# Weight-stream staging for the output projection, first weight load, and order of the first gate projection

A Trainium2 kernel in Tile, reviewed for correctness before it was run.

## The reference

~~~python
import math
import jax, jax.numpy as jnp
from jax import lax
import numpy as np
D_MODEL = 2048
BATCH = 1
SEQ = 512
DEPTH = 1
D_MIX = D_MODEL
A_HEADS = 8
A_QK_DIM = 64
A_V_DIM = 2 * A_QK_DIM
A_WIDTH = A_HEADS * A_V_DIM
B_HEADS = 8
B_LAT = 256
B_V_DIM = 128
B_WIDTH = B_HEADS * B_V_DIM
IDX_HEADS = 16
IDX_DIM = 64
TOPK_MAX = 256
N_BUCKETS = 32
MAX_DISTANCE = 128
N_BIAS_HEADS = A_HEADS + B_HEADS
Q_BLOCK = 128
EPS = 1e-6
IN_SIZES = (
    2 * A_HEADS * A_QK_DIM,
    2 * A_HEADS * A_QK_DIM,
    A_HEADS * A_V_DIM,
    A_WIDTH,
    B_HEADS * B_LAT,
    B_LAT,
    B_WIDTH,
    IDX_HEADS * IDX_DIM,
    IDX_DIM,
    IDX_HEADS,
)
N_IN = 2 * A_HEADS * A_QK_DIM * 2 + A_HEADS * A_V_DIM + A_WIDTH + B_HEADS * B_LAT + B_LAT + B_WIDTH + IDX_HEADS * IDX_DIM + IDX_DIM + IDX_HEADS
kernel_name = "hymba_diff_dsa_hybrid_layer"
def _split_points():
    pts, acc = [], 0
    for s in IN_SIZES[:-1]:
        acc += s
        pts.append(acc)
    return pts
def rmsnorm(x, g):
    xf = x.astype(jnp.float32)
    y = xf * lax.rsqrt(jnp.mean(xf * xf, axis=-1, keepdims=True) + EPS)
    return (y * g.astype(jnp.float32)).astype(x.dtype)
def t5_bucket(dist):
    n = jnp.maximum(dist, 0)
    max_exact = N_BUCKETS // 2
    nf = jnp.maximum(n, 1).astype(jnp.float32)
    large = max_exact + (jnp.log(nf / max_exact) / math.log(MAX_DISTANCE / max_exact)
                         * (N_BUCKETS - max_exact)).astype(jnp.int32)
    large = jnp.minimum(large, N_BUCKETS - 1)
    return jnp.where(n < max_exact, n, large)
def diff_attention(q, k, v, bias_tab, lam, sub_g, lam_init):
    B, T = q.shape[0], q.shape[1]
    scale = A_QK_DIM ** -0.5
    pos = jnp.arange(T)
    neg = jnp.finfo(jnp.float32).min
    def block(i):
        q0 = i * Q_BLOCK
        qb = lax.dynamic_slice_in_dim(q, q0, Q_BLOCK, axis=1)
        tq = q0 + jnp.arange(Q_BLOCK)
        dist = tq[:, None] - pos[None, :]
        bias = jnp.transpose(bias_tab[t5_bucket(dist)], (2, 0, 1))
        logits = jnp.einsum('btchd,bschd->bchts', qb, k).astype(jnp.float32) * scale + bias
        logits = jnp.where(dist >= 0, logits, neg)
        p = jax.nn.softmax(logits, axis=-1)
        a = p[:, 0] - lam * p[:, 1]
        return jnp.einsum('bhts,bshd->bthd', a.astype(v.dtype), v)
    o = lax.map(block, jnp.arange(T // Q_BLOCK))
    o = jnp.transpose(o, (1, 0, 2, 3, 4)).reshape(B, T, A_HEADS, A_V_DIM)
    return rmsnorm(o, sub_g) * (1.0 - lam_init)
def dsa_attention(q, ckv, iq, ik, iw, bias_tab, w_uv):
    B, T = q.shape[0], q.shape[1]
    S = ckv.shape[1]
    topk = min(TOPK_MAX, S // 4)
    scale = B_LAT ** -0.5
    idx_scale = IDX_DIM ** -0.5
    head_w_scale = IDX_HEADS ** -0.5
    pos = jnp.arange(S)
    neg = jnp.finfo(jnp.float32).min
    gather = jax.vmap(lambda c, s: c[s])
    def block(i):
        q0 = i * Q_BLOCK
        qb = lax.dynamic_slice_in_dim(q, q0, Q_BLOCK, axis=1)
        iqb = lax.dynamic_slice_in_dim(iq, q0, Q_BLOCK, axis=1)
        iwb = lax.dynamic_slice_in_dim(iw, q0, Q_BLOCK, axis=1)
        tq = q0 + jnp.arange(Q_BLOCK)
        rel = jax.nn.relu(jnp.einsum('bthd,bsd->bths', iqb, ik).astype(jnp.float32) * idx_scale)
        score = jnp.einsum('bths,bth->bts', rel, iwb.astype(jnp.float32) * head_w_scale)
        score = jnp.where(pos[None, None, :] <= tq[None, :, None], score, neg)
        _, sel = lax.top_k(score, topk)
        valid = sel <= tq[None, :, None]
        kv_sel = gather(ckv, sel)
        bias = bias_tab[t5_bucket(tq[None, :, None] - sel)]
        logits = (jnp.einsum('bthc,btkc->bhtk', qb, kv_sel).astype(jnp.float32) * scale
                  + jnp.transpose(bias, (0, 3, 1, 2)))
        logits = jnp.where(valid[:, None], logits, neg)
        p = jax.nn.softmax(logits, axis=-1)
        o_lat = jnp.einsum('bhtk,btkc->bthc', p.astype(kv_sel.dtype), kv_sel)
        return jnp.einsum('bthc,hcd->bthd', o_lat, w_uv)
    o = lax.map(block, jnp.arange(T // Q_BLOCK))
    return jnp.transpose(o, (1, 0, 2, 3, 4)).reshape(B, T, B_HEADS, B_V_DIM)
def setup_inputs(seed: int = 0) -> dict:
    key = jax.random.key(seed)
    ks = jax.random.split(key, 16)
    f32 = jnp.float32
    nrm = lambda k, shape, s: (jax.random.normal(k, shape, f32) * s)
    return {
        "x": nrm(ks[0], (BATCH, SEQ, D_MODEL), 1.0),
        "norm_pre_g": 1.0 + nrm(ks[1], (DEPTH, D_MODEL), 0.02),
        "w_in": nrm(ks[2], (DEPTH, D_MODEL, N_IN), D_MODEL ** -0.5),
        "lambda_q1": nrm(ks[3], (DEPTH, A_QK_DIM), 0.1),
        "lambda_k1": nrm(ks[4], (DEPTH, A_QK_DIM), 0.1),
        "lambda_q2": nrm(ks[5], (DEPTH, A_QK_DIM), 0.1),
        "lambda_k2": nrm(ks[6], (DEPTH, A_QK_DIM), 0.1),
        "subln_g": 1.0 + nrm(ks[7], (DEPTH, A_V_DIM), 0.02),
        "kv_norm_g": 1.0 + nrm(ks[8], (DEPTH, B_LAT), 0.02),
        "idx_k_norm_g": 1.0 + nrm(ks[9], (DEPTH, IDX_DIM), 0.02),
        "w_uv": nrm(ks[10], (DEPTH, B_HEADS, B_LAT, B_V_DIM), B_LAT ** -0.5),
        "rel_bias": nrm(ks[11], (N_BUCKETS, N_BIAS_HEADS), 0.1),
        "w_out": nrm(ks[12], (DEPTH, D_MIX, D_MODEL), D_MIX ** -0.5),
        "norm_post_g": 1.0 + nrm(ks[13], (DEPTH, D_MODEL), 0.02),
    }
def reference(x, norm_pre_g, w_in, lambda_q1, lambda_k1, lambda_q2, lambda_k2, subln_g,
              kv_norm_g, idx_k_norm_g, w_uv, rel_bias, w_out, norm_post_g):
    B, T, _ = x.shape
    pts = _split_points()
    bias_a = rel_bias[:, :A_HEADS]
    bias_b = rel_bias[:, A_HEADS:]
    for l in range(DEPTH):
        lam_init = 0.8 - 0.6 * math.exp(-0.3 * l)
        h = rmsnorm(x, norm_pre_g[l])
        proj = jnp.einsum('btd,dn->btn', h, w_in[l])
        qa, ka, va, za, qb, ckv, zb, iq, ik, iw = jnp.split(proj, pts, axis=-1)
        lam = (jnp.exp(jnp.sum(lambda_q1[l].astype(jnp.float32) * lambda_k1[l].astype(jnp.float32)))
               - jnp.exp(jnp.sum(lambda_q2[l].astype(jnp.float32) * lambda_k2[l].astype(jnp.float32)))
               + lam_init)
        o_a = diff_attention(qa.reshape(B, T, 2, A_HEADS, A_QK_DIM),
                             ka.reshape(B, T, 2, A_HEADS, A_QK_DIM),
                             va.reshape(B, T, A_HEADS, A_V_DIM),
                             bias_a, lam, subln_g[l], lam_init)
        o_a = o_a.reshape(B, T, A_WIDTH) * jax.nn.silu(za)
        o_b = dsa_attention(qb.reshape(B, T, B_HEADS, B_LAT),
                            rmsnorm(ckv, kv_norm_g[l]),
                            iq.reshape(B, T, IDX_HEADS, IDX_DIM),
                            rmsnorm(ik, idx_k_norm_g[l]),
                            iw, bias_b, w_uv[l])
        o_b = o_b.reshape(B, T, B_WIDTH) * jax.nn.silu(zb)
        y = jnp.einsum('btm,md->btd', jnp.concatenate([o_a, o_b], axis=-1), w_out[l])
        x = x + rmsnorm(y, norm_post_g[l])
    return x
_drawn_inputs = setup_inputs
def setup_inputs(seed=0):
    import zlib
    import numpy as np
    out = dict(_drawn_inputs(seed))
    spreads = {}
    factors = {'lambda_q1': 2.949,
     'lambda_q2': 8.0,
     'subln_g': 3.86,
     'kv_norm_g': 8.0,
     'idx_k_norm_g': 4.453,
     'norm_post_g': 3.92}
    for name, (base, spread) in spreads.items():
        noise = np.random.default_rng([zlib.crc32(name.encode()), seed]).standard_normal(out[name].shape)
        drawn = base * np.exp(spread * noise) if base else spread * noise
        out[name] = __import__('jax').numpy.asarray(drawn.astype(out[name].dtype))
    for name, factor in factors.items():
        out[name] = (out[name] * factor).astype(out[name].dtype)
    return out
~~~

## The kernel before

This version passed the check below.

~~~python
import math
import numpy as np
from concourse import bass, mybir
from concourse.masks import make_identity
F32 = mybir.dt.float32
F32R = mybir.dt.float32r
AF = mybir.ActivationFunctionType
OP = mybir.AluOpType
PSUM = bass.MemoryType.PSUM
DRAM = bass.MemoryType.DRAM
T = 512
D = 2048
KT = 16
H = 8
EPS = 1e-6
NB = 32
MAXD = 128
BIG = 3.4028234663852886e38
TOPK = 128
LEAD = 600
CUTS = ((0, 1), (1, 3), (3, 6), (6, 9), (9, 12), (12, 14), (14, 16))
CK = 336
def hybrid_layer(tc, xT, xn, wck, wT, wva, wuv, wo, vecs, gpost, lams, relb, oneh, out):
    nc = tc.nc
    from contextlib import ExitStack
    with ExitStack() as st:
        S = st.enter_context(tc.tile_pool(name="s", bufs=1))
        P = st.enter_context(tc.tile_pool(name="p", bufs=1, space=PSUM))
        DR = st.enter_context(tc.tile_pool(name="d", bufs=1, space=DRAM))
        def proj_bank():
            return P.tile([128, 512], F32, name="pj", bufs=3)
        def lg_bank():
            return P.tile([128, 512], F32, name="lg", bufs=2)
        def tr_bank():
            return P.tile([128, 512], F32, name="tr", bufs=2)
        def av_bank():
            return P.tile([128, 512], F32, name="av", bufs=1)
        def tmp(name="tq", bufs=2):
            return S.tile([128, 512], F32, name=name, bufs=bufs)
        def bcast(ap, n):
            return bass.AP(tensor=ap.tensor, offset=ap.offset, ap=[[0, 128], [1, n]])
        units = []
        def unit(ap, shape):
            units.append((ap, shape))
        for a, b in CUTS:
            unit(wck[:, a * CK:b * CK], (b - a, CK))
        for u in [8] + [x for m in range(8) for x in (m, 9 + m)] + list(range(17, 24)):
            for hf in range(2):
                unit(wT[u, hf], (8, 128))
        nxt = 24
        for p in range(2):
            for kq in range(8):
                unit(wva[p, kq], (2, 512))
        for _ in range(16):
            for hf in range(2):
                unit(wT[nxt, hf], (8, 128))
            nxt += 1
        for pr in range(4):
            unit(wuv[pr], (2, 256))
            for _ in range(4):
                for hf in range(2):
                    unit(wT[nxt, hf], (8, 128))
                nxt += 1
        plain = len(units)
        B11, B12, B21, B22, T1, T2, T3, T4 = range(8)
        tw = {(p, f, u): DR.tile([128, 1024], F32, name=f"tw{p}{f}{u}")
              for p in range(2) for f in (T1, T2, T3, T4) for u in range(4)}
        ORDER = [[(B11, u) for u in range(4)] + [(f, u) for f in (T4, B21) for u in range(3)] + [(T4, 3), (B21, 3)]
                 + [(f, u) for f in (T1, T2, T3, B22) for u in range(4)],
                 [(f, u) for f in (B11, T2, T3, T4, T1, B22, B21) for u in range(4)]]
        for p in range(2):
            for f, u in ORDER[p]:
                unit(wo[p, f, u] if f < 4 else tw[p, f, u], (2, 512))
        stage, ready, flags = {}, {}, {"begin": None, "limit": plain + 2}
        pos = {"load": 0, "split": 0, "use": 0}
        def lead():
            b = flags["begin"]
            return 0 if b is None else max(0, min(LEAD, tc.cur_priority - b))
        ring = [("wf", 2)] * 2
        def load_to(n):
            while pos["load"] < min(n, len(units), flags["limit"]):
                i = pos["load"]
                ap, shp = units[i]
                c = shp[0] * shp[1]
                if flags["begin"] is None:
                    nm, bf = "qk", 4
                else:
                    nm, bf = ring[0]
                    ring.append(ring.pop(0))
                with tc.high_priority(lead()):
                    if nm == "e":
                        stage[i] = [S.tile([128, 512], F32, name=nm, bufs=bf) for _ in range(2)]
                    else:
                        stage[i] = [S.tile([128, 1024], F32, name=nm, bufs=bf)[:, :c]]
                    m = c // len(stage[i])
                    for q, t in enumerate(stage[i]):
                        nc.sync.dma_start(t, ap[:, q * m:(q + 1) * m] if m < c else ap)
                pos["load"] += 1
        def combine(p, u):
            def add(dst, src):
                nc.gpsimd.dma_start(tw[p, dst, u], wo[p, src, u] if src < 4 else tw[p, src, u], accum_op=OP.add,
                                    max_dma_last_dim=1024)
            for dst, src in ((T1, B11), (T3, B12), (T2, B11), (T4, B21)):
                nc.gpsimd.dma_start(tw[p, dst, u], wo[p, src, u])
            add(T1, B12)
            add(T3, B22)
            yield
            add(T2, T3)
            add(T4, T2)
            yield
        def split_to(n):
            while pos["split"] < min(n, len(units), flags["limit"]):
                i = pos["split"]
                load_to(i + 1)
                nk, n1 = units[i][1]
                t = stage.pop(i)
                if i < len(units) - 4:
                    w = [S.tile([128, 1024], F32R, name=nm, bufs=3) for nm in ("wh", "wl")]
                    w = [[x[:, :nk * n1]] for x in w]
                else:
                    k0 = 2 * (i - len(units) + 4)
                    w = [[S.tile([128, 512], F32R, name=f"{nm}{k0 + k}") for k in range(2)] for nm in ("hh", "hl")]
                m = nk * n1 // max(len(w[0]), len(t))
                def pieces(tiles):
                    return [x[:, o:o + m] for x in tiles for o in range(0, x.shape[1], m)]
                with tc.high_priority(lead()):
                    for src, x, y in zip(pieces(t), pieces(w[0]), pieces(w[1])):
                        nc.scalar.copy(x, src)
                        nc.vector.tensor_tensor(y, src, x.bitcast(F32), op=OP.subtract)
                per = nk // len(w[0])
                ready[i] = [[x[k // per][:, k % per * n1:(k % per + 1) * n1] for k in range(nk)] for x in w]
                pos["split"] += 1
        def use(ahead=3):
            i = pos["use"]
            pos["use"] += 1
            if ahead:
                load_to(i + ahead + (3 if i >= plain else 1))
                split_to(i + ahead)
            return ready.pop(i)
        warm = S.tile([128, 1], F32, name="warm")
        nc.vector.memset(warm, 0.0)
        nc.scalar.activation(warm, warm, AF.Silu)
        idle = S.tile([128, 256], F32, name="pt2a")
        nc.vector.memset(idle, 0.0)
        pre = av_bank()
        for _ in range(4):
            nc.tensor.matmul(pre[:, :256], idle[:, :128], idle, start=True, stop=True)
        onec = S.tile([128, 1], F32, name="onec")
        nc.vector.memset(onec, 1.0)
        ident = S.tile([128, 128], F32, name="ident")
        make_identity(nc, ident)
        gp = S.tile([128, KT + 4], F32, name="gp")
        kg, ig = gp[:, KT:KT + 2], gp[:64, KT + 3:KT + 4]
        xts, hh, hl = [], [], []
        ckp = [lg_bank(), lg_bank(), proj_bank()]
        def triple(ps, a, b, x, y, k):
            nc.tensor.matmul(ps, a, x, start=(k == 0), stop=False)
            nc.tensor.matmul(ps, a, y, start=False, stop=False)
            nc.tensor.matmul(ps, b, x, start=False, stop=(k == KT - 1))
        for n, (ka, kb) in enumerate(CUTS):
            for k in range(ka, kb):
                t = S.tile([128, 512], F32, name=f"go{k}")
                nc.sync.dma_start(t, xT[k])
                xts.append(t)
                if k == 0:
                    nc.sync.dma_start(gp, vecs)
                    load_to(1)
                if k + 1 < KT and k + 1 == kb - 1:
                    load_to(n + 2)
            for k in range(ka, kb):
                a = S.tile([128, 512], F32R, name=f"hh{k}")
                b = S.tile([128, 512], F32R, name=f"hl{k}")
                nc.scalar.activation(a, xts[k], AF.Copy, scale=gp[:, k:k + 1])
                nc.vector.scalar_tensor_tensor(b, xts[k], gp[:, k:k + 1], a.bitcast(F32),
                                               op0=OP.mult, op1=OP.subtract)
                hh.append(a)
                hl.append(b)
            split_to(n + 1)
            wh, wl = use(0)
            for k in range(ka, kb):
                for u in range(3):
                    cs = slice(u * 128, min(u * 128 + 128, CK))
                    triple(ckp[u][:cs.stop - cs.start], wh[k - ka][:, cs], wl[k - ka][:, cs], hh[k], hl[k], k)
        flags["begin"] = tc.cur_priority
        mhalf = S.tile([128, 4], F32, name="mhalf")
        nc.vector.memset(mhalf, -0.5)
        def rstd(dst, ssq, n):
            nc.vector.tensor_scalar(dst, ssq, 1.0 / n, EPS, op0=OP.mult, op1=OP.add)
            flags["pool"] = nc.gpsimd.tensor_tensor(dst, dst, mhalf[:, :dst.shape[1]], op=OP.pow)
        def spread(row, bank):
            for i in range(4):
                nc.tensor.transpose(bank[:, i * 128:(i + 1) * 128], row[:, i:i + 1].to_broadcast([128, 128]), ident)
        ssx = S.tile([128, 8], F32, name="ssx")
        for i in range(4):
            for hf in range(2):
                t = S.tile([128, 1024], F32, name="v", bufs=3)
                nc.sync.dma_start(t, xn[i * 128:(i + 1) * 128, hf * 1024:(hf + 1) * 1024])
                nc.scalar.activation(t, t, AF.Square, accum_out=ssx[:, hf * 4 + i:hf * 4 + i + 1])
        rx = S.tile([128, 4], F32, name="rx")
        nc.vector.tensor_tensor(rx, ssx[:, 0:4], ssx[:, 4:8], op=OP.add)
        rstd(rx, rx, D)
        rB = S.tile([128, 512], F32, name="rB")
        bank = av_bank()
        spread(rx, bank)
        nc.scalar.copy(rB, bank)
        def proj_T(n0=0):
            ps = proj_bank()
            kk = 0
            while kk < KT:
                wh, wl = use()
                for a, b in zip(wh, wl):
                    triple(ps[:, n0:], a, b, hh[kk][:, n0:], hl[kk][:, n0:], kk)
                    kk += 1
            return ps
        def pair(name, bufs):
            return S.tile([128, 2, 512], F32R, name=name, bufs=bufs)
        def split(dst, src):
            nc.scalar.copy(dst[0], src)
            nc.vector.tensor_tensor(dst[1], src, dst[0].bitcast(F32), op=OP.subtract)
        def stacked(dst, t, c0=0):
            for g in range(2):
                r, o = slice(g * 64, g * 64 + 64), slice(64 - g * 64, 128 - g * 64)
                nc.scalar.copy(dst[r, g, c0:], t[r, c0:])
                nc.vector.tensor_tensor(dst[o, g, c0:], t[r, c0:], dst[r, g, c0:].bitcast(F32), op=OP.subtract)
        kz = S.tile([128, 2, 512], F32R, name="kz")
        for g in range(2):
            nc.gpsimd.memset(kz[64 - g * 64:128 - g * 64, g, :].bitcast(F32), 0.0)
        def dots(banks, q, k, kl, i):
            w = 128 * (i + 1)
            ts = slice(i * 128, w)
            for g in range(2):
                nc.tensor.matmul(banks[g][:, :w], q[:, g, ts], k[g][:, :w], start=True, stop=False)
            for g in range(2):
                nc.tensor.matmul(banks[g][:, :w], q[:, g, ts], kl[:, g, :w], start=False, stop=True)
        def scaled(ps, scale, n0=0):
            t = tmp()
            nc.vector.scalar_tensor_tensor(t[:, n0:], ps[:, n0:], scale, rB[:, n0:], op0=OP.mult, op1=OP.mult)
            return t
        ssq = P.tile([128, 4], F32, name="av", bufs=1)
        cks = []
        for u in range(2):
            t = S.tile([128, 512], F32, name="e", bufs=2)
            nc.vector.tensor_tensor(t, ckp[u], rB, op=OP.mult)
            cks.append(t)
        sqs = []
        for u in range(2):
            sq = tmp()
            nc.scalar.activation(sq, cks[u], AF.Square)
            sqs.append(sq)
        for i in range(4):
            for u in range(2):
                nc.tensor.matmul(ssq[:, i:i + 1], sqs[u][:, i * 128:(i + 1) * 128], onec, start=(u == 0), stop=(u == 1))
        rc = S.tile([128, 4], F32, name="rc")
        rstd(rc, ssq, 256)
        rcB = av_bank()
        spread(rc, rcB)
        ck = []
        for u in range(2):
            nc.vector.scalar_tensor_tensor(cks[u], cks[u], kg[:, u:u + 1], rcB, op0=OP.mult, op1=OP.mult)
            c = pair(f"ck{u}", 1)
            split((c[:, 0, :], c[:, 1, :]), cks[u])
            ck.append(c)
        ps = ckp[2]
        ikt = S.tile([128, 512], F32, name="strip", bufs=2)
        nc.vector.tensor_tensor(ikt[:80, :], ps[:80, :], rB[:80, :], op=OP.mult)
        sq = tmp()
        nc.scalar.activation(sq[:64, :], ikt[:64, :], AF.Square)
        ssi = P.tile([128, 4], F32, name="av", bufs=1)
        for i in range(4):
            nc.tensor.matmul(ssi[:, i:i + 1], sq[:64, i * 128:(i + 1) * 128], onec[:64, :], start=True, stop=True)
        ri = S.tile([128, 4], F32, name="ri")
        rstd(ri, ssi, 64)
        riB = av_bank()
        spread(ri, riB)
        iw = S.tile([128, 3, 16], F32, name="iw")
        pw = P.tile([128, 3, 16], F32, name="av", bufs=1)
        for i in range(3):
            nc.tensor.transpose(pw[:, i, :], ikt[64:80, (i + 1) * 128:(i + 2) * 128], ident[64:80, 64:80])
        nc.vector.tensor_scalar(iw, pw, 1.0 / 32, None, op0=OP.mult)
        ikn = S.tile([64, 512], F32, name="pt0b")
        nc.vector.scalar_tensor_tensor(ikn, ikt[:64, :], ig, riB[:64, :], op0=OP.mult, op1=OP.mult)
        ik = S.tile([128, 512], F32R, name="qk", bufs=4)
        for g in range(2):
            nc.scalar.copy(ik[g * 64:g * 64 + 64, :], ikn)
        for g in range(2):
            nc.vector.tensor_tensor(kz[g * 64:g * 64 + 64, g, :], ikn, ik[0:64, :].bitcast(F32), op=OP.subtract)
        rb = S.tile([NB, 16], F32, name="rb")
        nc.sync.dma_start(rb, relb)
        oh = S.tile([NB, 512], F32, name="pt0b")
        nc.sync.dma_start(oh, oneh)
        pb = tr_bank()
        nc.tensor.matmul(pb[:16, :], rb, oh, start=True, stop=True)
        bv = S.tile([16, 640], F32, name="v", bufs=3)
        nc.vector.memset(bv[:, 512:640], -BIG)
        nc.vector.tensor_copy(bv[:, :512], pb[:16, :])
        bd = DR.tile([16, 640], F32, name="bd")
        nc.gpsimd.dma_start(bd, bv)
        W = 768
        def strip(h):
            d = DR.tile([128, W], F32, name="table", bufs=2)
            nc.gpsimd.dma_start(bass.AP(tensor=d.tensor, offset=d.offset, ap=[[W + 1, 128], [1, 640]]),
                                bass.AP(tensor=bd.tensor, offset=bd.offset + h * 640, ap=[[0, 128], [1, 640]]))
            g = S.tile([128, 512], F32, name="strip", bufs=2)
            nc.sync.dma_start(g, d[:, 127:639])
            return g
        subg = S.tile([128, 1], F32, name="subg")
        nc.vector.tensor_scalar(subg, gp[:, KT + 2:KT + 3], 1.0 - (0.8 - 0.6 * math.exp(-0.3 * 0)), None, op0=OP.mult)
        lt = S.tile([128, 4, 64], F32, name="pt0a")
        nc.sync.dma_start(lt, bcast(lams, 256))
        nlam = S.tile([128, 2], F32, name="nlam")
        for i in range(2):
            nc.vector.tensor_tensor(lt[:, 2 * i, :], lt[:, 2 * i, :], lt[:, 2 * i + 1, :], op=OP.mult)
            nc.vector.tensor_reduce(nlam[:, i:i + 1], lt[:, 2 * i, :], axis=mybir.AxisListType.X, op=OP.add)
        nc.scalar.activation(nlam, nlam, AF.Exp)
        nc.vector.tensor_tensor(nlam[:, 0:1], nlam[:, 1:2], nlam[:, 0:1], op=OP.subtract)
        nc.vector.tensor_scalar(nlam[:, 0:1], nlam[:, 0:1], -(0.8 - 0.6 * math.exp(-0.3 * 0)), None, op0=OP.add)
        go = []
        def gate():
            m = len(go)
            ps = proj_T()
            t = tmp()
            nc.vector.tensor_tensor(t, ps, rB, op=OP.mult)
            g = S.tile([128, 512], F32, name=f"go{m}")
            nc.scalar.activation(g, t, AF.Silu)
            go.append(g)
        def select():
            for i in range(1, 4):
                flags["pool"] = nc.gpsimd.affine_select(sc[i][:, i * 128:], sc[i][:, i * 128:], [[-1, 128]], OP.is_ge, -BIG,
                                                        base=0, channel_multiplier=1)
            yield
            for rnd in range(TOPK // 8):
                for i in range(1, 4):
                    m8 = S.tile([128, 8], F32, name=f"m8{i}", bufs=2)
                    nc.vector.max(m8, sc[i])
                    nc.vector.match_replace(sc[i], m8, sc[i], -BIG)
                yield
            for i in range(1, 4):
                nc.vector.tensor_scalar(sc[i], sc[i], -BIG, -BIG, op0=OP.is_gt, op1=OP.mult)
            yield
        gate()
        sc = [None] + [S.tile([128, 128 * (i + 1)], F32, name=f"sc{i}") for i in range(1, 4)]
        for m in range(8):
            ps = proj_T(n0=128)
            t = scaled(ps, 1.0, 128)
            iq = pair("v", 3)
            stacked(iq, t, 128)
            for i in range(1, 4):
                w = 128 * (i + 1)
                banks = [lg_bank(), lg_bank()]
                dots(banks, iq, (ik, ik), kz, i)
                for g in range(2):
                    h = 2 * m + g
                    re = S.tile([128, 512], F32, name="e", bufs=2)
                    nc.scalar.activation(re[:, :w], banks[g][:, :w], AF.Relu)
                    if h == 0:
                        nc.vector.tensor_scalar(sc[i], re[:, :w], iw[:, i - 1, h:h + 1], None, op0=OP.mult)
                    else:
                        nc.vector.scalar_tensor_tensor(sc[i], re[:, :w], iw[:, i - 1, h:h + 1], sc[i],
                                                       op0=OP.mult, op1=OP.add)
            gate()
        sel = select()
        next(sel)
        while len(go) < 16:
            gate()
            next(sel)
        offs = (0, 512, 896, 1152)
        def transpose_p(a):
            pt = []
            for j in range(4):
                w = 512 - 128 * j
                bank = tr_bank()
                for i in range(j, 4):
                    nc.tensor.transpose(bank[:, (i - j) * 128:(i - j + 1) * 128], a[i][:, j * 128:(j + 1) * 128], ident)
                hi = S.tile([128, w], F32R, name=f"pt{j}a")
                lo = S.tile([128, w], F32R, name=f"pt{j}b")
                split((hi, lo), bank[:, :w])
                pt.append((hi, lo))
            return pt
        def values(pt, v, po):
            for j in range(4):
                hi, lo = pt[j]
                for n, (x, y) in enumerate(((0, hi), (0, lo), (1, hi))):
                    nc.tensor.matmul(po[:, j * 128:], v[:, x, j, :], y, start=(j == 0 and n == 0),
                                     stop=(j == 3 and n == 2))
        vh = {}
        def new_v():
            return S.tile([128, 2, 4, 128], F32R, name="v", bufs=3)
        vd = [DR.tile([128, 4, 512], F32, name=f"vd{p}") for p in range(2)]
        def project_va(p):
            banks = [[proj_bank(), proj_bank(), proj_bank(), av_bank()],
                     [lg_bank(), lg_bank(), tr_bank(), tr_bank()]][p]
            for kq in range(8):
                wh, wl = use()
                for i in range(4):
                    ts = slice(i * 128, (i + 1) * 128)
                    for k in range(2):
                        kk = kq * 2 + k
                        nc.tensor.matmul(banks[i], hh[kk][:, ts], wh[k], start=(kk == 0), stop=False)
                        nc.tensor.matmul(banks[i], hh[kk][:, ts], wl[k], start=False, stop=False)
                        nc.tensor.matmul(banks[i], hl[kk][:, ts], wh[k], start=False, stop=(kk == 15))
                if kq % 2:
                    next(sel, None)
            for i in range(4):
                t = tmp()
                nc.scalar.activation(t, banks[i], AF.Copy, scale=rx[:, i:i + 1])
                nc.scalar.dma_start(vd[p][:, i], t)
        def load_va(h):
            t = S.tile([128, 4, 128], F32, name="vr")
            nc.sync.dma_start(t, vd[h // 4][:, :, h % 4 * 128:h % 4 * 128 + 128])
            return t
        def project_vb(pr):
            wh, wl = use()
            banks = [proj_bank().rearrange("p (a c) -> p a c", a=2) for _ in range(2)]
            for i in range(4):
                o = banks[i // 2][:, i % 2, :]
                ts = slice(i * 128, (i + 1) * 128)
                for u in range(2):
                    nc.tensor.matmul(o, ck[u][:, 0, ts], wh[u], start=(u == 0 and i % 2 == 0), stop=False)
                    nc.tensor.matmul(o, ck[u][:, 0, ts], wl[u], start=False, stop=False)
                    nc.tensor.matmul(o, ck[u][:, 1, ts], wh[u], start=False, stop=(u == 1 and i % 2 == 1))
            for hd in range(2):
                v = new_v()
                cs = slice(hd * 128, (hd + 1) * 128)
                for b in range(2):
                    src = banks[b][:, :, cs]
                    split((v[:, 0, 2 * b:2 * b + 2, :], v[:, 1, 2 * b:2 * b + 2, :]), src)
                vh[2 * pr + hd] = v
        def project_qk(scale):
            ps = proj_T()
            t = scaled(ps, scale)
            q = pair("qk", 4)
            split((q[:, 0, :], q[:, 1, :]), t)
            return q
        def softmax_a(h, q, k, kl):
            g = strip(h)
            a = []
            for i in range(4):
                w = 128 * (i + 1)
                gs = g[:, 384 - 128 * i:]
                banks = [lg_bank(), lg_bank()]
                dots(banks, q, (k[:, 0, :], k[:, 1, :]), kl, i)
                e1 = S.tile([128, w], F32, name=f"a{i}")
                e2 = S.tile([128, 512], F32, name="e", bufs=2)[:, :w]
                mx = S.tile([128, 2], F32, name="mx", bufs=4)
                sm = S.tile([128, 2], F32, name="sm", bufs=4)
                for c, e in enumerate((e1, e2)):
                    nc.vector.tensor_tensor_reduce(e, banks[c][:, :w], gs, -1.0, BIG, OP.add, OP.min, mx[:, c:c + 1])
                    nc.scalar.activation(e, e, AF.Exp, bias=mx[:, c:c + 1], scale=-1.0, accum_out=sm[:, c:c + 1])
                nc.vector.reciprocal(sm, sm)
                nc.vector.tensor_scalar(mx[:, 0:1], sm[:, 1:2], nlam[:, 0:1], None, op0=OP.mult)
                nc.scalar.activation(e2, e2, AF.Copy, scale=mx[:, 0:1])
                nc.vector.scalar_tensor_tensor(e1, e1, sm[:, 0:1], e2, op0=OP.mult, op1=OP.add)
                a.append(e1)
            return a
        def head_a(h, q, k, kl):
            pt = transpose_p(softmax_a(h, q, k, kl))
            po = av_bank()
            values(pt, vh.pop(h), po)
            sq = tmp("sq", 1)
            nc.scalar.activation(sq, po, AF.Square)
            nc.vector.scalar_tensor_tensor(go[h], po, subg, go[h], op0=OP.mult, op1=OP.mult)
            ss = P.tile([128, 4], F32, name="tr", bufs=2)
            for i in range(4):
                nc.tensor.matmul(ss[:, i:i + 1], sq[:, i * 128:(i + 1) * 128], onec, start=True, stop=True)
            ro = S.tile([128, 4], F32, name="ro", bufs=2)
            rstd(ro, ss, 128)
            spread(ro, po)
            nc.vector.tensor_tensor(go[h], go[h], po, op=OP.mult)
        def head_b(h, q):
            g = strip(8 + h)
            a = []
            for i in range(4):
                w = 128 * (i + 1)
                gs = g[:, 384 - 128 * i:]
                bank = lg_bank()
                n = 0
                for u in range(2):
                    for x, y in ((0, 0), (0, 1), (1, 0)):
                        nc.tensor.matmul(bank[:, :w], q[u][:, x, i * 128:(i + 1) * 128], ck[u][:, y, :w],
                                         start=(n == 0), stop=(n == 5))
                        n += 1
                e = S.tile([128, w], F32, name=f"a{i}")
                if i:
                    nc.vector.tensor_tensor(e, gs, sc[i], op=OP.add)
                    gs = e
                mx = S.tile([128, 2], F32, name="mx", bufs=4)
                sm = S.tile([128, 2], F32, name="sm", bufs=4)
                nc.vector.tensor_tensor_reduce(e, bank[:, :w], gs, -1.0, BIG, OP.add, OP.min, mx[:, 0:1])
                nc.scalar.activation(e, e, AF.Exp, bias=mx[:, 0:1], scale=-1.0, accum_out=sm[:, 0:1])
                nc.vector.reciprocal(sm[:, 0:1], sm[:, 0:1])
                nc.vector.tensor_scalar(e, e, sm[:, 0:1], None, op0=OP.mult)
                a.append(e)
            pt = transpose_p(a)
            po = av_bank()
            values(pt, vh.pop(h), po)
            nc.vector.tensor_tensor(go[8 + h], po, go[8 + h], op=OP.mult)
        combos = (None for p in range(2) for u in range(4) for _ in combine(p, u))
        def sums():
            with tc.issue_after(flags["pool"].ins):
                next(combos)
        for p in range(2):
            project_va(p)
            if p == 0:
                vr = load_va(0)
        for h in range(8):
            next(sel, None)
            sums()
            v = new_v()
            split((v[:, 0], v[:, 1]), vr)
            vh[h] = v
            if h < 7:
                vr = load_va(h + 1)
            t = scaled(proj_T(), 0.125)
            q = pair("qk", 4)
            stacked(q, t)
            t = scaled(proj_T(), 1.0)
            k = pair("qk", 4)
            kl = kz
            for g in range(2):
                r, o = slice(g * 64, g * 64 + 64), slice(64 - g * 64, 128 - g * 64)
                nc.scalar.copy(k[r, g, :], t[r, :])
                nc.scalar.copy(k[o, g, :], t[r, :])
                nc.vector.tensor_tensor(kl[r, g, :], t[r, :], k[r, g, :].bitcast(F32), op=OP.subtract)
            next(sel, None)
            head_a(h, q, k, kl)
        for _ in sel:
            pass
        lo, up = slice(0, 256), slice(256, 512)
        pairs, F = [], {}
        def split_x(j, cs):
            if j == len(pairs):
                pairs.append([S.tile([128, 512], F32R, name=f"{nm}{j}") for nm in ("hh", "hl")])
            a, b = pairs[j]
            split((a[:, cs], b[:, cs]), go[j][:, cs])
        ring.append(("e", 2))
        def split_y(j):
            y = [S.tile([128, 512], F32R, name=f"{nm}{8 + j}") for nm in ("hl", "hh")]
            split(y, go[8 + j])
            F["a12", j], F["a22", j] = ([x[:, cs] for x in y] for cs in (lo, up))
        for h in range(8):
            if h % 2 == 0:
                project_vb(h // 2)
            sums()
            q = [project_qk(1.0 / 16), project_qk(1.0 / 16)]
            if h == 7:
                for j in range(8):
                    split_x(j, lo)
                    if j < 7:
                        split_y(j)
            head_b(h, q)
            eng = nc.gpsimd if h < 7 else nc.vector
            if h == 6:
                with tc.issue_after(flags["pool"].ins):
                    for a, b, c in ((0, 128, 1024), (256, 384, D), (384, 512, D)):
                        nc.gpsimd.dma_start(out[a:b, :c], xn[a:b, :c])
            flags["pool"] = eng.tensor_tensor(go[h][:, up], go[8 + h][:, up], go[h][:, up], op=OP.subtract)
        flags["limit"] = len(units)
        ring.append(("ck1", 1))
        split_y(7)
        split_x(7, up)
        zhome = [("qk", 4)] * 4 + [("v", 3)] * 3 + [("ck0", 1)]
        whome = [("kz", 1), ("tq", 2), ("tq", 2), ("sq", 1), ("rB", 1), ("pt0a", 1)]
        ws = []
        for nm, bf in whome:
            if nm == "kz":
                t = S.tile([128, 2, 2, 256], F32R, name=nm)
                ws += [(t[:, 0, 0], t[:, 0, 1]), (t[:, 1, 0], t[:, 1, 1])]
            else:
                t = S.tile([128, 2, 256], F32R, name=nm, bufs=bf)
                ws.append((t[:, 0], t[:, 1]))
        ws.append([S.tile([128, 256], F32R, name=nm) for nm in ("pt2a", "pt2b")])
        for j in range(8):
            if j != 7:
                split_x(j, up)
            t = S.tile([128, 512], F32, name=("pt0b", "sc3")[j % 2])
            s3 = S.tile([128, 256], F32, name=("a1", "sc1")[j % 2])
            nc.vector.tensor_tensor(t[:, up], go[j][:, up], go[j][:, lo], op=OP.add)
            nc.gpsimd.tensor_tensor(s3, t[:, up], go[8 + j][:, up], op=OP.subtract)
            nc.gpsimd.tensor_tensor(t[:, lo], t[:, up], go[8 + j][:, lo], op=OP.subtract)
            z = S.tile([128, 2, 512], F32R, name=zhome[j][0], bufs=zhome[j][1])
            split((z[:, 0, :], z[:, 1, :]), t)
            split(ws[j], s3)
            F["s4", j], F["e2", j] = ([z[:, x, cs] for x in range(2)] for cs in (lo, up))
            F["s3", j] = ws[j]
            F["a11", j], F["d1", j] = ([t[:, cs] for t in pairs[j]] for cs in (lo, up))
        banks = [proj_bank, proj_bank, proj_bank, lg_bank, lg_bank, tr_bank, tr_bank, av_bank]
        def bank():
            banks.append(banks.pop(0))
            return banks[-1]()
        def part(ps, form, i, u, w, cs=slice(0, 512)):
            wh, wl = w
            ts = slice(i * 128, (i + 1) * 128)
            for k in range(2):
                kk = 2 * u + k
                a, b = F[form, kk]
                nc.tensor.matmul(ps, a[:, ts], wh[k][:, cs], start=(kk == 0), stop=False)
                nc.tensor.matmul(ps, a[:, ts], wl[k][:, cs], start=False, stop=False)
                nc.tensor.matmul(ps, b[:, ts], wh[k][:, cs], start=False, stop=(kk == 7))
        def unit_of(ps, form, u):
            w = use()
            for i in range(2):
                part(ps[i], form, i, u, w)
        def product(form):
            ps = [bank(), bank()]
            for u in range(4):
                unit_of(ps, form, u)
            return ps
        ssy = S.tile([128, 4, 4], F32, name="ssy")
        ys = {}
        def sub(dst, a, b, eng=None):
            (eng or nc.vector).tensor_tensor(dst, a, b, op=OP.subtract)
        def square(y, i, n):
            junk = S.tile([128, 512], F32, name="a3")
            w = y.shape[1]
            nc.scalar.activation(junk[:, :w], y, AF.Square, accum_out=ssy[:, i, n:n + 1])
        def done(y, i, n, gB):
            square(y, i, n)
            nc.vector.tensor_tensor(y, y, gB, op=OP.mult)
            ys[i, n] = y
        def others(i, n):
            base = S.tile([128, 1], F32, name="base", bufs=2)
            c, d = [x for x in range(4) if x != n][1:]
            nc.vector.tensor_tensor(base, ssy[:, i, 0:1], ssy[:, i, c:c + 1], op=OP.add)
            nc.vector.tensor_tensor(base, base, ssy[:, i, d:d + 1], op=OP.add)
            nc.vector.tensor_scalar(base, base, 1.0 / D, EPS, op0=OP.mult, op1=OP.add)
            return base
        def more(dst, i, n, base):
            nc.vector.scalar_tensor_tensor(dst, ssy[:, i, n:n + 1], 1.0 / D, base, op0=OP.mult, op1=OP.add)
        def rows(i, q):
            return out[i * 128:(i + 1) * 128, q * 512:(q + 1) * 512]
        def final(i, ry, xs):
            nc.gpsimd.tensor_tensor(ry, ry, mhalf[:, 0:1], op=OP.pow)
            for q in range(4):
                y = ys[i, q]
                if xs[q] is None:
                    nc.scalar.activation(y, y, AF.Copy, scale=ry)
                    nc.gpsimd.dma_start(rows(i, q), y, accum_op=OP.add)
                    continue
                if i == 1 and q == 1:
                    t = S.tile([128, 512], F32, name="sc3")
                    nc.scalar.activation(t, y, AF.Copy, scale=ry)
                    nc.gpsimd.tensor_tensor(y, t, xs[q], op=OP.add)
                else:
                    nc.vector.scalar_tensor_tensor(y, y, ry, xs[q], op0=OP.mult, op1=OP.add)
                nc.sync.dma_start(rows(i, q), y)
        for p in range(2):
            n1, n2 = 2 * p, 2 * p + 1
            res = [S.tile([128, 512], F32, name=f"go{8 * p + j}") for j in range(8)]
            ra, rb_, rc_, rd = (res[2 * x:2 * x + 2] for x in range(4))
            gBs = []
            for n in (n1, n2):
                gB = S.tile([128, 512], F32, name="strip", bufs=2)
                nc.gpsimd.dma_start(gB, bcast(gpost[n], 512))
                gBs.append(gB)
            P1 = product("a11")
            for i in range(2):
                nc.scalar.copy(ra[i], P1[i])
            if p == 0:
                P4, P2 = [bank(), bank()], [bank(), bank()]
                for us in (range(3), range(3, 4)):
                    for ps, form in ((P4, "a22"), (P2, "a12")):
                        for u in us:
                            unit_of(ps, form, u)
                for i in range(2):
                    nc.scalar.copy(rb_[i], P4[i])
                for i in range(2):
                    nc.vector.tensor_tensor(rc_[i], P2[i], ra[i], op=OP.add)
                    done(rc_[i], i, n1, gBs[0])
                P5 = product("d1")
                for i in range(2):
                    nc.scalar.copy(rd[i], P5[i])
                P6 = product("e2")
                for i in range(2):
                    sub(ra[i], P6[i], ra[i])
                    sub(rb_[i], rb_[i], ra[i], nc.gpsimd)
                    sub(ra[i], ra[i], rd[i], nc.gpsimd)
                P7 = product("s3")
                for i in range(2):
                    nc.vector.tensor_tensor(rb_[i], P7[i], rb_[i], op=OP.add)
                    sub(rd[i], ra[i], P7[i])
                    done(rb_[i], 2 + i, n1, gBs[0])
                    done(rd[i], 2 + i, n2, gBs[1])
                P3 = product("s4")
                for i in range(2):
                    sub(ra[i], ra[i], P3[i])
                    done(ra[i], i, n2, gBs[1])
                continue
            P6 = product("e2")
            for i in range(2):
                sub(rd[i], P6[i], ra[i])
            P7 = product("s3")
            for i in range(2):
                sub(rc_[i], rd[i], P7[i])
            P4 = product("a22")
            for i in range(2):
                sub(rb_[i], P4[i], rc_[i])
                done(rb_[i], 2 + i, n1, gBs[0])
            k = S.tile([128, 2, 512], F32, name="kz")
            t = [k[:, 0], k[:, 1]] + [S.tile([128, 512], F32, name=nm, bufs=bf) for nm, bf in whome[1:5]]
            xs = {0: [None, None] + t[:2], 1: t[2:], 2: [None] * 4, 3: [None] * 4}
            for i in range(2):
                for q in range(4):
                    if xs[i][q] is not None:
                        nc.sync.dma_start(xs[i][q], xn[i * 128:(i + 1) * 128, q * 512:(q + 1) * 512])
            P5 = product("d1")
            for i in range(2):
                base = others(2 + i, n2)
                sub(rc_[i], rc_[i], P5[i])
                done(rc_[i], 2 + i, n2, gBs[1])
                ry = S.tile([128, 1], F32, name="ry", bufs=2)
                more(ry, 2 + i, n2, base)
                sub(rd[i], rd[i], P5[i])
                final(2 + i, ry, xs[2 + i])
            P3 = product("s4")
            for i in range(2):
                sub(rd[i], rd[i], P3[i])
                done(rd[i], i, n2, gBs[1])
            w = [use() for u in range(4)]
            for i in range(2):
                base = others(i, n1)
                ry = S.tile([128, 1], F32, name="ry", bufs=2)
                ys[i, n1] = ra[i]
                cuts = (0, 512) if i == 0 else (0, 256, 512)
                for a, b in zip(cuts, cuts[1:]):
                    cs = slice(a, b)
                    ps = bank()[:, cs]
                    for u in range(4):
                        part(ps, "a12", i, u, w[u], cs)
                    nc.vector.tensor_tensor(ra[i][:, cs], ps, ra[i][:, cs], op=OP.add)
                    square(ra[i][:, cs], i, n1)
                    more(ry if b == 512 else base, i, n1, base)
                    nc.vector.tensor_tensor(ra[i][:, cs], ra[i][:, cs], gBs[0][:, cs], op=OP.mult)
                final(i, ry, xs[i])
def _bucket_rows():
    n = np.arange(512)[::-1].astype(np.int64)
    me = NB // 2
    nf = np.maximum(n, 1).astype(np.float32)
    large = me + (np.log(nf / np.float32(me)) / np.float32(math.log(MAXD / me)) * np.float32(NB - me)).astype(np.int32)
    b = np.where(n < me, n, np.minimum(large, NB - 1))
    return (np.arange(NB)[:, None] == b[None, :]).astype(np.float32)
def _layout(inputs):
    f = {k: np.asarray(v) for k, v in inputs.items()}
    x = f["x"].reshape(T, D)
    w = f["w_in"].reshape(D, -1)
    blk = lambda c: w[:, c:c + 128]
    cols = [blk(7424 + 128 * m) for m in range(8)]
    cols += [blk(3072 + 128 * m) for m in range(8)]
    cols += [blk(6400 + 128 * m) for m in range(8)]
    for h in range(8):
        for o in (0, 1024):
            cols.append(np.concatenate([w[:, o + h * 64:o + h * 64 + 64], w[:, o + 512 + h * 64:o + 512 + h * 64 + 64]], 1))
    cols += [blk(4096 + 128 * m) for m in range(16)]
    def tiles(c, nk):
        n = c.shape[1]
        return c.reshape(KT // nk, nk, 128, n).transpose(0, 2, 1, 3).reshape(KT // nk, 128, nk * n)
    wt = np.stack([tiles(c, 8) for c in cols])
    wck = np.concatenate([w[:, 6144:6400], w[:, 8448:8528]], 1)
    pad = np.zeros(64, np.float32)
    vecs = np.concatenate([f["norm_pre_g"].reshape(KT, 128).T, f["kv_norm_g"].reshape(2, 128).T,
                           f["subln_g"].reshape(128, 1),
                           np.concatenate([f["idx_k_norm_g"].reshape(64), pad])[:, None]], 1)
    wva = np.stack([tiles(w[:, 2048 + 512 * p:2560 + 512 * p], 2) for p in range(2)])
    uv = f["w_uv"].reshape(4, 2, 2, 128, 128)
    wuv = uv.transpose(0, 3, 2, 1, 4).reshape(4, 128, 512)
    wout = f["w_out"].reshape(2, 1024, 2, 2, 512).transpose(2, 0, 3, 1, 4)
    wo = wout.reshape(2, 4, 4, 2, 128, 512).transpose(0, 1, 2, 4, 3, 5).reshape(2, 4, 4, 128, 1024)
    return {
        "xT": np.ascontiguousarray(x.T).reshape(KT, 128, T),
        "xn": x,
        "wck": wck.reshape(KT, 128, CK).transpose(1, 0, 2).reshape(128, KT * CK),
        "wT": wt, "wva": wva, "wuv": wuv, "wo": wo,
        "vecs": vecs,
        "gpost": f["norm_post_g"].reshape(4, 512),
        "lams": np.concatenate([f[f"lambda_{x}"].reshape(64) for x in ("q1", "k1", "q2", "k2")]),
        "relb": f["rel_bias"],
        "oneh": _bucket_rows(),
    }
def kernel(**inputs):
    import concourse.bacc as _bacc
    import concourse.tile as _tile
    from concourse.bass_utils import run_bass_kernel_spmd as _run
    nc = _bacc.Bacc("TRN2", target_bir_lowering=False, num_devices=1)
    arrays, args = {}, []
    for name, a in _layout(inputs).items():
        a = np.ascontiguousarray(a)
        arrays[f"in_{name}_dram"] = a
        args.append(nc.dram_tensor(f"in_{name}_dram", a.shape, mybir.dt.from_np(a.dtype), kind="ExternalInput").ap())
    args.append(nc.dram_tensor("out_0_dram", (T, D), F32, kind="ExternalOutput").ap())
    with _tile.TileContext(nc, schedule_with_timeline_sim=True) as tc:
        hybrid_layer(tc, *args)
    r = _run(nc, [arrays], core_ids=[0])
    return r.results[0]["out_0_dram"].reshape(1, T, D)
~~~

## The change

The change feeds the weight stream better at both ends of the kernel. The first weight slice is issued from the scalar queue before any other work, so it overlaps the first activations. The second gate projection is moved ahead of the first index-score dots, so the tensor engine has work while that query pair is split. In the output projection the staging ring gains a fourth buffer as soon as its first unit is loaded: the `kz` buffer stays in the ring for eight units, and `ck1` takes its place afterwards.

~~~diff
--- before.py
+++ after.py
@@ -84,8 +84,12 @@
                 c = shp[0] * shp[1]
                 if flags["begin"] is None:
                     nm, bf = "qk", 4
                 else:
+                    if i == plain:
+                        ring.append(("kz", 1))
+                    if i == plain + 8:
+                        ring[ring.index(("kz", 1))] = ("ck1", 1)
                     nm, bf = ring[0]
                     ring.append(ring.pop(0))
                 with tc.high_priority(lead()):
                     if nm == "e":
@@ -93,9 +97,9 @@
                     else:
                         stage[i] = [S.tile([128, 1024], F32, name=nm, bufs=bf)[:, :c]]
                     m = c // len(stage[i])
                     for q, t in enumerate(stage[i]):
-                        nc.sync.dma_start(t, ap[:, q * m:(q + 1) * m] if m < c else ap)
+                        (nc.sync if i else nc.scalar).dma_start(t, ap[:, q * m:(q + 1) * m] if m < c else ap)
                 pos["load"] += 1
         def combine(p, u):
             def add(dst, src):
                 nc.gpsimd.dma_start(tw[p, dst, u], wo[p, src, u] if src < 4 else tw[p, src, u], accum_op=OP.add,
@@ -136,8 +140,9 @@
             if ahead:
                 load_to(i + ahead + (3 if i >= plain else 1))
                 split_to(i + ahead)
             return ready.pop(i)
+        load_to(1)
         warm = S.tile([128, 1], F32, name="warm")
         nc.vector.memset(warm, 0.0)
         nc.scalar.activation(warm, warm, AF.Silu)
         idle = S.tile([128, 256], F32, name="pt2a")
@@ -163,9 +168,8 @@
                 nc.sync.dma_start(t, xT[k])
                 xts.append(t)
                 if k == 0:
                     nc.sync.dma_start(gp, vecs)
-                    load_to(1)
                 if k + 1 < KT and k + 1 == kb - 1:
                     load_to(n + 2)
             for k in range(ka, kb):
                 a = S.tile([128, 512], F32R, name=f"hh{k}")
@@ -343,8 +347,10 @@
             ps = proj_T(n0=128)
             t = scaled(ps, 1.0, 128)
             iq = pair("v", 3)
             stacked(iq, t, 128)
+            if m == 0:
+                gate()
             for i in range(1, 4):
                 w = 128 * (i + 1)
                 banks = [lg_bank(), lg_bank()]
                 dots(banks, iq, (ik, ik), kz, i)
@@ -356,9 +362,10 @@
                         nc.vector.tensor_scalar(sc[i], re[:, :w], iw[:, i - 1, h:h + 1], None, op0=OP.mult)
                     else:
                         nc.vector.scalar_tensor_tensor(sc[i], re[:, :w], iw[:, i - 1, h:h + 1], sc[i],
                                                        op0=OP.mult, op1=OP.add)
-            gate()
+            if m:
+                gate()
         sel = select()
         next(sel)
         while len(go) < 16:
             gate()
@@ -554,9 +561,8 @@
                     for a, b, c in ((0, 128, 1024), (256, 384, D), (384, 512, D)):
                         nc.gpsimd.dma_start(out[a:b, :c], xn[a:b, :c])
             flags["pool"] = eng.tensor_tensor(go[h][:, up], go[8 + h][:, up], go[h][:, up], op=OP.subtract)
         flags["limit"] = len(units)
-        ring.append(("ck1", 1))
         split_y(7)
         split_x(7, up)
         zhome = [("qk", 4)] * 4 + [("v", 3)] * 3 + [("ck0", 1)]
         whome = [("kz", 1), ("tq", 2), ("tq", 2), ("sq", 1), ("rB", 1), ("pt0a", 1)]
~~~

## The check

The check is the build for the chip, then a run in the instruction-level simulator with its race detector on. The run must end, and the outputs must be finite and agree with the reference within bounds. The ways it can end:

A. it passes
B. a data race: two accesses to the same memory (SBUF, PSUM or DRAM) that nothing orders, a PSUM bank conflict among them
C. a semaphore race: a wait that different increments can meet, or an increment or clear that is not ordered with a wait and can change what the wait sees
D. deadlock or hang: instructions wait on each other for ever, whether the build finds the cycle, the simulator stops, or the run times out
E. NaN or inf turns up in an output or on the way
F. wrong values: finite, but they differ from the reference by more than the check allows
G. a read of memory that was never written or still holds another tile's data, or an access out of bounds
H. the build refuses the kernel: no space, an operand or instruction that the hardware rules do not allow, or a check of the builder such as low-precision accumulation
I. the chip stops the program with an error

## The review, before the run

**Early load of unit 0.** `load_to(1)` now runs before `warm`. It writes a `qk` tile (bufs 4) by `nc.scalar.dma_start`, with shape (1, 336) as before. `split_to(1)` still finds `stage[0]`, and Tile orders the DMA before the split. Safe.

**Moved gate.** For `m == 0`, `gate()` now follows `stacked` and precedes the dots. The dots take no weight units, so the order remains gate, iq 0, gate, iq 1. The `tq` (2), `pj` (3) and `go1` slots are released by work that does not depend on the dots. Safe.

**Unit counts.** There are 7 + 48 + 16 + 32 + 36 = 139 units before the output projection, so `plain` = 139. The output projection adds 56 units.

**Ring.** Before unit 139 the ring holds three entries: two `wf` and one `e`, the latter appended after the A heads. At `i == plain`, `ring.append(("kz", 1))` puts `kz` last. Units plain, plain+1 and plain+2 take the three old entries. `kz` goes to plain+3 and plain+7, then `ck1` replaces it. The `ring.index` lookup succeeds and both buffers are 4 KiB per partition. `ck1` has no other late user; its last readers are in B head 7. Safe.

**The `kz` slot, least trusted.** Tag `kz` has one slot. Its tiles in code order are:
1. The original `kz`, last read by A head 7.
2. The `whome` tile `S.tile([128, 2, 2, 256], F32R, name=nm)`, holding `F["s3", 0]` and `F["s3", 1]`.
3. The stage of plain+3.
4. The stage of plain+7.
5. `k` in the second pass.

The position of tile 3 follows from the limit. While the B heads run, `flags["limit"]` is `plain + 2`, so plain+2 and later cannot load. After the limit is raised, `split_y(7)`, `split_x(7, up)` and the whole `j` loop run, and none of them calls `load_to`. That loop writes tile 2 through `split(ws[j], s3)` for j = 0 and 1. Only then does `product("a11")` call `use()`, whose `load_to(plain + 6)` issues the DMA of plain+3 into `kz`. `high_priority(lead())` can move ready work forward, but tiles of one tag take their slot in the code order of their first writes.

Tile 2 is released only after its last reader. `product("s3")` reads it with T3 units plain+20..23 in pass 0, and again with plain+36..39 in pass 1. So the load of plain+3 waits for matmuls that use plain+39.

Those matmuls wait for plain+3 in turn. `split_to` puts every unit but the last four into `wh` and `wl`, each with three slots and first written in unit order. `wh` for plain+4 cannot precede `wh` for plain+3, and that one reads the stage that has no slot. `P1` also lacks its u = 3 product.

The cycle is: DMA of plain+3 → release of tile 2 → s3 matmuls → later `wh` splits → split of plain+3 → DMA of plain+3. No other slot breaks it, because `kz` has bufs 1. Previously `kz` went from tile 2 straight to `k`, created after the last s3 product, which was safe.

The one escape would be the 600-step lead letting both loads take `kz` ahead of the `ws` writes. In-order first writes within a tag rule that out.

**Other risks.** Arithmetic, DRAM tables, PSUM tags and accumulation flags are unchanged. No new raw semaphore, uninitialised read or dtype appears.

Chances: A 9%, B 1%, C 1%, D 84%, E 0.5%, F 1%, G 1.5%, H 1.5%, I 0.5%.

Forecast: D

## The result

The version deadlocked.

~~~text
DeadlockException: Deadlock detected!
Tile wf_7763 (needed by I-7764, InstDMACopy from kernel.py::101) is waiting for a slot of tag 'wf' (without tag= or offset=, a tile's tag is its name) of pool 's' (bufs=2); all of that tag's slots are held by wf_7703, wf_7705.
Tile e_7807 (needed by I-7809, InstDMACopy from kernel.py::101) is waiting for a slot of tag 'e' (without tag= or offset=, a tile's tag is its name) of pool 's' (bufs=2); all of that tag's slots are held by e_7725, e_7726.
Tile strip_8301 (needed by I-8302, InstDMACopy from kernel.py::659) is waiting for a slot of tag 'strip' (without tag= or offset=, a tile's tag is its name) of pool 's' (bufs=2); all of that tag's slots are held by strip_7691, strip_7693.
Tile ck1_7903 (needed by I-7904, InstDMACopy from kernel.py::101) is waiting for a slot of tag 'ck1' (without tag= or offset=, a tile's tag is its name) of pool 's' (bufs=1); all of that tag's slots are held by ck1_7827.
Tile kz_7701 (needed by I-7702, InstDMACopy from kernel.py::101) is waiting for a slot of tag 'kz' (without tag= or offset=, a tile's tag is its name) of pool 's' (bufs=1); all of that tag's slots are held by kz_7580.
Tile tq_8632 (needed by I-8638, InstDMACopy from kernel.py::710) is waiting for a slot of tag 'tq' (without tag= or offset=, a tile's tag is its name) of pool 's' (bufs=2); all of that tag's slots are held by tq_7581, tq_7582.
Tile sq_8634 (needed by I-8640, InstDMACopy from kernel.py::710) is waiting for a slot of tag 'sq' (without tag= or offset=, a tile's tag is its name) of pool 's' (bufs=1); all of that tag's slots are held by sq_7583.
Tile rB_8635 (needed by I-8641, InstDMACopy from kernel.py::710) is waiting for a slot of tag 'rB' (without tag= or offset=, a tile's tag is its name) of pool 's' (bufs=1); all of that tag's slots are held by rB_7584.
If the tiles on a line above must be live at the same time, raise bufs= for their tag or give some of them another tag.
  line 795, in kernel: with _tile.TileContext(nc, schedule_with_timeline_sim=True) as tc:
~~~

## The repair

A later version passed the same check. Against the failing version:

~~~diff
--- before.py
+++ after.py
@@ -71,7 +71,7 @@
         for p in range(2):
             for f, u in ORDER[p]:
                 unit(wo[p, f, u] if f < 4 else tw[p, f, u], (2, 512))
-        stage, ready, flags = {}, {}, {"begin": None, "limit": plain + 2}
+        stage, ready, flags = {}, {}, {"begin": None, "limit": plain + 3}
         pos = {"load": 0, "split": 0, "use": 0}
         def lead():
             b = flags["begin"]
@@ -85,12 +85,11 @@
                 if flags["begin"] is None:
                     nm, bf = "qk", 4
                 else:
-                    if i == plain:
-                        ring.append(("kz", 1))
-                    if i == plain + 8:
-                        ring[ring.index(("kz", 1))] = ("ck1", 1)
-                    nm, bf = ring[0]
-                    ring.append(ring.pop(0))
+                    if i == plain + 5:
+                        ring.append(("ck1", 1))
+                    nm, bf = ring[0] if i != plain + 2 else ("kz", 1)
+                    if i != plain + 2:
+                        ring.append(ring.pop(0))
                 with tc.high_priority(lead()):
                     if nm == "e":
                         stage[i] = [S.tile([128, 512], F32, name=nm, bufs=bf) for _ in range(2)]
~~~

## Which parts matter

Each of these was run through the same check:

- only the part of the repair at lines 74 to 74 (from `stage, ready, flags = {}, {}, {"begin": None, "limit": plain + 2}`) of the failing version: deadlocked, as before
- only the part of the repair at lines 88 to 93 (from `if i == plain:`) of the failing version: deadlocked ("DeadlockException: Deadlock detected! / Tile e_7723 (needed by I-7725, InstDMACopy from kernel.py::100) is waiting for a slot of tag 'e' (without tag= or offset=, a tile's tag is its name) of pool 's' (bufs=2); all of that tag's slots are held by e_7699, e_7700. / Tile wf_7745 (needed by I-7746, InstDMACopy from kernel.py::100) is waiting for a slot of tag 'wf' (without tag= or offset=, a tile's tag is its name) of pool 's' (bufs=2); all of that tag's slots are held by wf_7703, wf_7705.")

## Why

The fault is the place of `kz` in the staging ring. `if i == plain:` with `ring.append(("kz", 1))` puts `kz` behind two `wf` entries and one `e`. So unit plain+2 takes `e`, plain+3 takes `kz`, plain+4 and plain+5 take `wf`, plain+6 takes `e` and plain+7 takes `kz`.

Code order of the two tiles that matter:
- `flags["limit"]` is `plain + 2` until the B heads end, so only plain and plain+1 are loaded by then.
- The `whome` loop then makes the holder. Message tiles kz_7580, tq_7581, tq_7582, sq_7583 and rB_7584 follow the order of `whome`. The `j` loop writes it by `split(ws[j], s3)`.
- After that, the first `use()` of `product("a11")` calls `load_to(plain + 6)`. Counting on from strip_7693 gives its DMA 7694, two bank tiles, the `e` pair 7697 and 7698, and its DMAs 7699 and 7700. Then come kz_7701 and I-7702, so kz_7701 is the stage of plain+3.

The later tile kz_7701 therefore waits for the earlier kz_7580. That one holds `F["s3", 0]` and `F["s3", 1]`, whose last readers are the u = 0 matmuls of the pass 1 `product("s3")`, unit plain+36, since `kk = 2 * u + k`. That unit needs its own split. `wh` and `wl` are first written in unit order, and the split of plain+3 cannot run without its stage. The wait closes on itself.

The other lines follow from this. wf_7703 and wf_7705 are plain+4 and plain+5, loaded but never split, and they block wf_7763 (plain+8). e_7725 and e_7726 are plain+6 and block e_7807 (plain+10). ck1_7827 (plain+11) blocks ck1_7903 (plain+15). The `tq`, `sq` and `rB` waiters are pass 1 `xs` tiles behind the remaining `whome` tiles. The pass 1 `strip` tile waits behind pass 0 gains.

The repair moves one staging use of `kz` ahead of the `whome` tile. `"limit": plain + 3` lets the last `use()` of B head 7, at plain-1, reach plain+2, because it calls `load_to(plain + 3)`. The new ring code gives exactly that unit `("kz", 1)`, and no other. The order becomes original `kz`, stage of plain+2, `whome` tile, `k`. The split of plain+2 comes later in code than the `whome` write, but it needs nothing from the s3 operands. So the slot is freed and the wait ends. This is a cure, bought by using `kz` for one unit only.

Neither part suffices:
- With line 74 alone, plain+2 loads early into `e`, and plain+3 still asks for `kz` after `whome`. It deadlocked as before.
- With lines 88 to 93 alone, plain+2 gets `kz` but the old limit still holds its load until after `whome`. In that run e_7699, e_7700, wf_7703 and wf_7705 count out as plain+3 to plain+5, with 7697 and 7698 left for one tile and one DMA. This assumes equal numbering before that point. The printed excerpt shows no `kz` line.

The early load of unit 0 and the moved `gate()` stay in the version that passed, so they do not cause it by themselves. The `ck1` lines were not isolated. When `ck1` must join the ring is not settled. An early `kz` stage with the failing version's `ck1` timing is not run.

## On a chip

Nothing reaches a chip: the tool stops at the `TileContext` line, while the kernel is being built. If the same waits were emitted by hand, the engines would wait for ever, which fits the page "Debugging Trainium Hangs", where an unsatisfiable set of waits is named as a usual cause. If the wait were dropped instead, the code shows that the load of plain+3 could overwrite s3 operands still to be read; neither case was run.

## The review in hindsight

The forecast and the cause were both right. The deciding step was listing the tiles of tag `kz` in code order and using `flags["limit"]` to place the stage of plain+3 after the `whome` tile. The review then asked when that tile is released: "So the load of plain+3 waits for matmuls that use plain+39."

The second half closed the loop through `wh`: "`wh` for plain+4 cannot precede `wh` for plain+3". The message bears this out, since `wf` and `e` stages of plain+4 to plain+6 are held and never consumed, while no `wh` line appears. The 600-step lead was considered as an escape and rejected by first-write order, which the result confirms. One detail is off: `F["s3", 0]` and `F["s3", 1]` are read at u = 0 only, so the tile is released after the matmuls of plain+36, not plain+39. The cycle is the same.

## What to carry to other kernels

When a buffer joins a staging ring, list every tile of its tag in the order of first writes and find the last reader of the tile just ahead of the new one. If that reader consumes data that comes later in the same stream, and the stream is consumed in order, one slot makes a cycle. Work out which unit really gets the buffer and at which call its load is traced, because a limit or prefetch distance can move it past another tile. In this repair the ring choice and the limit changed together, and either alone deadlocked.
